# A change to a kernel

A Trainium2 kernel in raw Bass. Each change is traced through the code before it is run; then its result is given, and at the end why.

## The inputs

From the reference program:

~~~python
D_MODEL = 1024
BATCH = 1
SEQ = 1024
DEPTH = 2
DEC_BATCH = 8
DEC_SEQ = 1
PAST_LEN = 256
PAGE_SIZE = 128
N_EVEN = (DEPTH + 1) // 2
N_ODD = DEPTH // 2
MIX_WIDTH = D_MODEL
A_WIDTH = MIX_WIDTH // 2
A_GROUPS = 4
A_GROUP_DIM = A_WIDTH // A_GROUPS
A_CHUNK = 128
B_HEADS = 4
B_HEAD_DIM = (MIX_WIDTH // 2) // B_HEADS
B_WIDTH = B_HEADS * B_HEAD_DIM
B_CONV = 4
B_CHUNK = 64
C_HEADS = 8
C_HEAD_DIM = MIX_WIDTH // (2 * C_HEADS)
C_VDIM = 2 * C_HEAD_DIM
C_QBLOCK = 128
D_FF = ((8 * D_MODEL // 3 + 127) // 128) * 128
FFN_CONV = 3
EPS = 1e-6
EVEN_IN = 2 * A_WIDTH + 4 * B_WIDTH + 2 * B_HEADS
EVEN_SPLITS = [A_WIDTH, 2 * A_WIDTH, 2 * A_WIDTH + 3 * B_WIDTH, 2 * A_WIDTH + 4 * B_WIDTH, 2 * A_WIDTH + 4 * B_WIDTH + B_HEADS]
ODD_IN = 3 * MIX_WIDTH
kernel_name = "hybrid_gmlp_gdn_diffattn_step"
~~~

The reference program's inputs, by name, type and shape:

~~~text
x_prompt: float32 [1, 1024, 1024]
x_sample: float32 [8, 1, 1024]
cache_k: float32 [1, 20, 128, 8, 2, 64]
cache_v: float32 [1, 20, 128, 8, 128]
page_table: int32 [8, 2]
state_gdn: float32 [1, 8, 4, 128, 128]
state_gdn_conv: float32 [1, 8, 3, 1536]
state_ffn_conv: float32 [2, 8, 2, 2816]
norm_mix_pre: float32 [2, 1024]
norm_mix_post: float32 [2, 1024]
norm_ffn_pre: float32 [2, 1024]
norm_ffn_post: float32 [2, 1024]
w_in_even: float32 [1, 1024, 3080]
a_v_norm: float32 [1, 512]
a_w_s: float32 [1, 4, 128, 128]
a_b_s: float32 [1, 4, 128]
b_conv_w: float32 [1, 4, 1536]
b_a_log: float32 [1, 4]
b_dt_bias: float32 [1, 4]
b_out_norm: float32 [1, 128]
w_out_even: float32 [1, 1024, 1024]
w_in_odd: float32 [1, 1024, 3072]
c_lambda: float32 [1, 4, 64]
c_subln: float32 [1, 128]
w_out_odd: float32 [1, 1024, 1024]
w_ffn_gate: float32 [2, 1024, 2816]
w_ffn_up: float32 [2, 1024, 2816]
w_ffn_conv: float32 [2, 3, 2816]
b_ffn_conv: float32 [2, 2816]
w_ffn_down: float32 [2, 2816, 1024]
~~~

## The kernel

This version passes the check below. Parts that the changes do not touch are left out, as marked.

~~~python
import math
from contextlib import ExitStack
import numpy as np
import concourse.bass as bass
from concourse import mybir
ALU = mybir.AluOpType
ACT = mybir.ActivationFunctionType
F32 = mybir.dt.float32
F32R = mybir.dt.float32r
I32 = mybir.dt.int32
AX_X = mybir.AxisListType.X
P = 128
D = 1024
KD = D // P
PROMPT = 1024
SAMPLES = 8
# ... lines 17 to 23 left out
HEADS_C = 8
EPS = 1e-6
MASKED = -1e30
PAGES = 2
PAST = PAGES * P
# ... lines 29 to 52 left out
    dist = (np.arange(PROMPT) - (PROMPT - P))[None, :] - i[:, None]
# ... lines 54 to 56 left out
    head = (i // SAMPLES) % HEADS_C
# ... lines 58 to 63 left out
    def __init__(self, eng, sem, base=0):
        self.eng, self.sem, self.base, self.n = eng, sem, base, 0
# ... lines 66 to 89 left out
        self.squared, self.split, self.added = sem(name + "_squared"), sem(name + "_split"), sem(name + "_added")
        self.sq, self.sqh, self.sql, self.onesr, self.ps, self.r = sq, sqh, sql, onesr, ps, r
# ... lines 92 to 111 left out
    steps.done(act.activation(out, sums, ACT.Ln, scale=scale, bias=eps_col))
    return act.activation(out, out, ACT.Exp, scale=-0.5)
def stage_load_x(nc, T, x_prompt, x_sample, gains, consts):
    with ExitStack() as ctx:
        sb = lambda n, s, d=F32: ctx.enter_context(nc.sbuf_tensor("ld_" + n, s, d))
        sem = lambda n: nc.alloc_semaphore("ld_" + n)
        xin, xs, grow = sb("xin", [P, 2, D]), sb("xs", [SAMPLES, D]), sb("grow", [8, D])
        const_in, small_in, landed = sem("const_in"), sem("small_in"), [sem("landed0"), sem("landed1")]
        turned, moved = [sem("turned0"), sem("turned1")], [sem("moved0"), sem("moved1")]
        small_turned, prepared = sem("small_turned"), sem("prepared")
        src = x_prompt.rearrange("b (t p) d -> (b t) p d", p=P)
# ... lines 123 to 166 left out
def stage_norm(nc, T, name, post_row, pre_row, x_scratch, want_h=True):
    with ExitStack() as ctx:
        sb = lambda n, s, d=F32: ctx.enter_context(nc.sbuf_tensor(name + n, s, d))
        sem = lambda n: nc.alloc_semaphore(name + n)
# ... lines 171 to 245 left out
            def _(pool):
                for k in range(KD if want_h else 0):
                    pool.wait_ge(hi_done, k + 1)
                    pool.tensor_tensor(T.hl[:, k, :], sq[:, k % 2, :], T.hh[:, k, :], ALU.subtract).then_inc(lo_done, 1)
            @block.tensor
            def _(pe):
                if post:
                    for k in range(KD):
                        ss1.tensor(pe, k, k == 0, k == KD - 1)
                for k in range(KD if want_h else 0):
                    ss2.tensor(pe, k, k == 0, k == KD - 1)
def stage_project(nc, T, name, w, m_tiles, out_scratch=None, tail=None):
    BODY = 4
    n_iter = m_tiles // BODY
    with ExitStack() as ctx:
        sb = lambda n, s, d=F32: ctx.enter_context(nc.sbuf_tensor(name + n, s, d))
        sem = lambda n: nc.alloc_semaphore(name + n)
# ... lines 263 to 280 left out
                def load(i):
                    for b in range(2):
                        sp.wait_ge(lo[2 * b + 1], i)
                        sp.dma_start(raw[b], wk[:, :, bass.ds((2 * i + b) * 256, 256)]).then_inc(landed[b], 16)
                def store(j, i):
                    if out_scratch is not None:
                        sp.wait_ge(moved[j], i + 1)
                        sp.dma_start(rows[bass.ds(BODY * i + j, 1), :, :].rearrange("a p n -> p (a n)"),
                                     out[:, j % 2, :]).then_inc(stored[j], 16)
# ... lines 290 to 365 left out
def stage_ffn(nc, T, name, layer, w_gate, w_up, w_down, w_conv, b_conv, state, out_prompt, out_sample):
    ROWS = 2 * SAMPLES + 4
    with ExitStack() as ctx:
        sb = lambda n, s, d=F32: ctx.enter_context(nc.sbuf_tensor(name + n, s, d))
        sem = lambda n: nc.alloc_semaphore(name + n)
# ... lines 371 to 380 left out
        rows_in, turned, prm_done = sem("rows_in"), sem("turned"), sem("prm_done")
# ... lines 382 to 397 left out
            def _(sp):
                for b in range(SAMPLES):
                    sp.dma_start(rows[2 * b:2 * b + 2, :], state[layer, b]).then_inc(rows_in, 16)
                sp.dma_start(rows[2 * SAMPLES:2 * SAMPLES + 3, :], w_conv).then_inc(rows_in, 16)
                sp.dma_start(rows[2 * SAMPLES + 3:ROWS, :], b_conv).then_inc(rows_in, 16)
# ... lines 403 to 410 left out
            def _(dve):
                dve.memset(gate[:, 0:2], 0.0)
                dve.wait_ge(turned, 1)
                dve.tensor_copy(prm[:], T.ps[:, 6, 0:FT * ROWS].rearrange("p (t r) -> p t r", r=ROWS)).then_inc(prm_done, 1)
# ... lines 415 to 433 left out
                def split(s, g):
                    act.wait_ge(landed[s % 2], 16 * g + 16)
                    act.wait_ge(made[s], g)
                    act.activation(slot_h[s], raws[s % 2][:, :, P * (s // 2):P * (s // 2) + P],
                                   ACT.Copy).then_inc(hi[s], 1)
# ... lines 439 to 473 left out
                def split(s, g):
                    pool.wait_ge(hi[s], g + 1)
                    pool.tensor_tensor(slot_l[s], raws[s % 2][:, :, P * (s // 2):P * (s // 2) + P], slot_h[s],
                                              ALU.subtract).then_inc(lo[s], 1)
# ... lines 478 to 591 left out
            def _(pe):
                for t in range(FT):
                    ins = pe.transpose(flat[:, P * t:P * t + P], last[:, t, :], T.ident)
                ins.then_inc(keep_turned, 1)
            @block.vector
            def _(dve):
                dve.wait_ge(keep_turned, 1)
                dve.tensor_copy(kept_rows, flat[:, 0:FF]).then_inc(keep_moved, 1)
# ... lines 600 to 607 left out
    T = Trunk()
    sb = lambda n, s, d=F32: ctx.enter_context(nc.sbuf_tensor(n, s, d))
    T.ps = ctx.enter_context(nc.psum_tensor("ps", [P, 8, 512], F32))
    T.wraw, T.wh, T.wl = sb("wraw", [P, 6144]), sb("wh", [P, 6144], F32R), sb("wl", [P, 6144], F32R)
    T.con, T.onesr, T.eps = sb("con_sb", [P, 512]), sb("onesr", [P, P], F32R), sb("eps", [P, 1])
    T.ident = T.con[:, C_ID:C_ID + P]
    T.one = sb("one", [P, 1])
    T.gain = sb("gain", [P, KD, 8])
    T.acc = sb("acc", [P, KD, TOK])
# ... lines 617 to 619 left out
        self.ctx, self.nc, self.T, self.name = ExitStack(), nc, T, name
    def __enter__(self):
        self.T.hh = self.ctx.enter_context(self.nc.sbuf_tensor(self.name + "hi", [P, KD, TOK], F32R))
        self.T.hl = self.ctx.enter_context(self.nc.sbuf_tensor(self.name + "lo", [P, KD, TOK], F32R))
# ... lines 624 to 634 left out
            def _(act):
                for k in range(KD):
                    act.activation(T.hh[:, k, :], T.acc[:, k, :], ACT.Copy).then_inc(hi, 1)
            @block.vector
            def _(dve):
                for k in range(KD):
                    dve.wait_ge(hi, k + 1)
                    dve.tensor_tensor(T.hl[:, k, :], T.acc[:, k, :], T.hh[:, k, :], ALU.subtract).then_inc(lo, 1)
def stage_gmlp(nc, T, proj, v_gain, w_s, b_s, chunk_v):
    G = 4
    with ExitStack() as ctx:
        sb = lambda n, s, d=F32: ctx.enter_context(nc.sbuf_tensor("ga_" + n, s, d))
        sem = lambda n: nc.alloc_semaphore("ga_" + n)
        u, v, rstd = sb("u", [P, G, TOK]), sb("v", [P, G, TOK]), sb("rstd", [P, TOK])
        vt, mixed = sb("vt", [P, 2, G, P]), sb("mixed", [P, 2, G, P])
        wn, wt, bias = sb("wn", [P, G, P]), sb("wt", [P, G, P]), sb("bias", [P, G, P])
        w00, gain, incl = sb("w00", [P, G]), sb("gain", [P, G]), T.con[:, C_INCL:C_INCL + P]
        sm, cv = sb("sm", [P, G, SAMPLES]), sb("cv", [SAMPLES, G * P])
# ... lines 653 to 656 left out
        v_in, u_in, par_in, out_done = sem("v_in"), sem("u_in"), sem("par_in"), sem("out_done")
        v_act, u_act, rstd_done, act_own = sem("v_act"), sem("u_act"), sem("rstd_done"), sem("act_own")
        normed, w_turned, w_masked = sem("normed"), sem("w_turned"), sem("w_masked")
        turned, vt_moved, mixed_made, mix_moved = sem("turned"), sem("vt_moved"), sem("mixed_made"), sem("mix_moved")
# ... lines 661 to 754 left out
def head_norms(nc, T, name, tiles, scale, factor, after=None):
    n = len(tiles)
    with ExitStack() as ctx:
        sb = lambda s_, s, d=F32: ctx.enter_context(nc.sbuf_tensor(name + s_, s, d))
        sem = lambda s_: nc.alloc_semaphore(name + s_)
# ... lines 760 to 765 left out
        rooted, scaled, act_own = sem("rooted"), sem("scaled"), sem("act_own")
# ... lines 767 to 802 left out
def stage_conv_b(nc, T, proj, qkv, gates, w_conv, state, a_log, dt_bias, consts, out_prompt, out_sample):
    M = 3 * HEADS_B
    TAPS = 4
    ROWS = (TAPS - 1) * SAMPLES + TAPS
    KEEP = TAPS - 1 + SAMPLES
    W = M * P
    with ExitStack() as ctx:
        sb = lambda n, s, d=F32: ctx.enter_context(nc.sbuf_tensor("cb_" + n, s, d))
        sem = lambda n: nc.alloc_semaphore("cb_" + n)
# ... lines 812 to 819 left out
        rows_in, turned, prm_done, gates_in = sem("rows_in"), sem("turned"), sem("prm_done"), sem("gates_in")
# ... lines 821 to 824 left out
        mt = proj.rearrange("(m p) n -> m p n", p=P)
# ... lines 826 to 910 left out
            def _(act):
                with act.Fori(0, M // 2) as i:
                    for r in range(2):
                        act.wait_ge(conved, 2 * i + r + 1)
                        act.activation(one(qkv, 2 * i + r), conv[:, r, :], ACT.Silu).then_inc(silued, 1)
# ... lines 916 to 919 left out
            def _(pe):
                for t in range(M):
                    ins = pe.transpose(flat[:, P * t:P * t + P], last[:, t, :], T.ident)
                ins.then_inc(k_turned, 1)
            @block.vector
            def _(dve):
                dve.wait_ge(k_turned, 1)
                dve.tensor_copy(kept_rows, flat[:, 0:W]).then_inc(k_moved, 1)
# ... lines 928 to 934 left out
def stage_delta(nc, T, qkv, gates, consts, state_out):
    H = HEADS_B
    LV = 7
    with ExitStack() as ctx:
        sb = lambda n, s, d=F32: ctx.enter_context(nc.sbuf_tensor("gd_" + n, s, d))
        sem = lambda n: nc.alloc_semaphore("gd_" + n)
        masks, sel, cap = sb("masks", [P, LV, P]), sb("sel", [64, 8, P]), sb("cap", [P, P])
        tiles, rows = sb("tiles", [P, 3 * H, P]), sb("rows", [64, P])
# ... lines 943 to 946 left out
        bank = [T.ps[:, n, :].rearrange("p (h n) -> p h n", h=H) for n in range(8)]
# ... lines 948 to 952 left out
        staged, gates_spread, kv_turned, kk_made = sem("staged"), sem("gates_spread"), sem("kv_turned"), sem("kk_made")
# ... lines 954 to 960 left out
        o_made, o_moved, s_made, s_updated = sem("o_made"), sem("o_moved"), sem("s_made"), sem("s_updated")
# ... lines 962 to 964 left out
            def _(sp):
                sp.dma_start(masks[:], consts[:, C_LEVEL:C_LEVEL + LV * P].rearrange("p (l n) -> p l n", l=LV)
                             ).then_inc(con_in, 16)
                sp.dma_start(sel[:], consts[0:64, C_SEL:C_SEL + 8 * P].rearrange("p (l n) -> p l n", l=8)
                             ).then_inc(con_in, 16)
            @block.vector
            def _(dve):
                dve.memset(state[:], 0.0)
                dve.tensor_scalar(cap[:], T.con[:, C_INCL:C_INCL + P], -MASKED, MASKED, ALU.mult, ALU.add
                                  ).then_inc(cap_done, 1)
                dve.wait_ge(con_in, 32)
        with nc.Block() as block:
# ... lines 977 to 1035 left out
            def _(dve):
                with dve.Fori(0, NCHUNK) as c:
                    steps = Steps(dve, dve_own, 1 * c)
                    dve.wait_ge(s_made, c)
                    cols = bass.ds(P * c, P)
# ... lines 1041 to 1116 left out
            def _(sp):
                sp.wait_ge(s_updated, H * NCHUNK)
                sp.dma_start(state_out.rearrange("h d e -> d h e"), state[:]).then_inc(out_done, 16)
                sp.wait_ge(out_done, 16)
def stage_delta_sample(nc, T, qkv, gates, consts, state_in, state_out):
    H, B = HEADS_B, SAMPLES
    J = H * B
    with ExitStack() as ctx:
        sb = lambda n, s, d=F32: ctx.enter_context(nc.sbuf_tensor("gs_" + n, s, d))
        sem = lambda n: nc.alloc_semaphore("gs_" + n)
        sel, st, kq = sb("sel", [64, 8, P]), sb("st", [P, J, P]), sb("kq", [P, J, 2])
        beta, a, qk, prod, u, o, vs, srows = (sb(n, [P, J]) for n in "beta a qk prod u o vs srows".split())
        kt, ut = sb("kt", [J, P]), sb("ut", [J, P])
# ... lines 1130 to 1132 left out
        turned, ud_done, outer, st_new, out_done = sem("turned"), sem("ud_done"), sem("outer"), sem("st_new"), sem("out_done")
        with nc.Block() as block:
# ... lines 1135 to 1166 left out
            def _(act):
                act.wait_ge(spread, 1)
                act.activation(a[:], T.ps[:, 1, J:2 * J], ACT.Exp).then_inc(a_done, 1)
            @block.vector
            def _(dve):
# ... lines 1172 to 1193 left out
                dve.tensor_copy(kt[:], T.ps[0:J, 3, 0:P]).then_inc(ud_done, 1)
                steps.done(dve.tensor_copy(ut[:], T.ps[0:J, 3, P:2 * P]))
                dve.tensor_tensor(ud, over(ut[:], J), per_column(T.ident[0:J, 0:J], P), ALU.mult).then_inc(ud_done, 1)
                for half in range(2):
                    for n in range(16):
                        j = 16 * half + n
                        dve.wait_ge(outer, 4 * half + n // 4 + 1)
                        dve.scalar_tensor_tensor(out=st[:, j, :], in0=st[:, j, :], scalar=a[:, j:j + 1],
                                                 in1=T.ps[:, 4 + n // 4, P * (n % 4):P * (n % 4) + P],
                                                 op0=ALU.mult, op1=ALU.add).then_inc(st_new, 1)
def stage_gate_z(nc, T, proj, g_out):
    H = HEADS_B
    with ExitStack() as ctx:
# ... lines 1207 to 1211 left out
            def _(sp):
                sp.dma_start(z[:], proj.rearrange("(m p) n -> p m n", p=P)[:, 20:24, :]).then_inc(z_in, 16)
                sp.dma_start(gain[:], g_out.rearrange("(a b) -> a b", b=1)).then_inc(z_in, 16)
            @block.scalar
            def _(act):
                act.wait_ge(z_in, 32)
                act.activation(z[:], z[:], ACT.Silu).then_inc(zs, 1)
        head_norms(nc, T, "gz", [T.acc[:, H + h, :] for h in range(H)], 1.0 / P, lambda k: gain[:], lambda k: z[:, k, :])
# ... lines 1220 to 1232 left out
def stage_lambda(nc, T, nlam, subln_cols, subln_rows, c_lambda, c_subln):
    with ExitStack() as ctx:
        sem = lambda n: nc.alloc_semaphore("lm_" + n)
        lq = ctx.enter_context(nc.sbuf_tensor("lm_lq", [P, 4, 64], F32))
        pr = ctx.enter_context(nc.sbuf_tensor("lm_pr", [P, 2, 64], F32))
        sm = ctx.enter_context(nc.sbuf_tensor("lm_sm", [P, 2], F32))
        par_in, own, exped = sem("par_in"), sem("own"), sem("exped")
        with nc.Block() as block:
            @block.sync
            def _(sp):
                sp.dma_start(lq[:], c_lambda.rearrange("a d -> (a d)").partition_broadcast(P)).then_inc(par_in, 16)
                sp.dma_start(subln_rows, c_subln.partition_broadcast(P)).then_inc(par_in, 16)
                sp.dma_start(subln_cols, c_subln.rearrange("(a b) -> a b", b=1)).then_inc(par_in, 16)
            @block.vector
            def _(dve):
                steps = Steps(dve, own)
                dve.wait_ge(par_in, 48)
                steps.note(dve.tensor_scalar(subln_rows, subln_rows, 1.0 - LAM_INIT, None, ALU.mult))
                steps.note(dve.tensor_scalar(subln_cols, subln_cols, 1.0 - LAM_INIT, None, ALU.mult))
                steps.done(dve.tensor_tensor(pr[:], lq[:, 0:4:2, :], lq[:, 1:4:2, :], ALU.mult))
                steps.note(dve.tensor_reduce(sm[:], pr[:], AX_X, ALU.add))
                dve.wait_ge(exped, 1)
                dve.scalar_tensor_tensor(out=nlam, in0=sm[:, 1:2], scalar=-LAM_INIT, in1=sm[:, 0:1], op0=ALU.add,
                                         op1=ALU.subtract)
            @block.scalar
            def _(act):
                act.wait_ge(own, 4)
                act.activation(sm[:], sm[:], ACT.Exp).then_inc(exped, 1)
def stage_attention(nc, T, proj, consts, nlam, subln_rows, k_out, v_out):
# ... lines 1262 to 1286 stand in the diff
        w_turned, wt_moved, av_made, o_moved, squared = (sem(n) for n in "w_turned wt_moved av_made o_moved squared".split())
        logged, rooted, normed = sem("logged"), sem("rooted"), sem("normed")
        mt = proj.rearrange("(m p) n -> m p n", p=P)
# ... lines 1290 to 1295 stand in the diff
            def _(sp):
                sp.dma_start(dist[:], consts[:, C_DIST:C_DIST + PROMPT]).then_inc(con_in, 16)
                sp.dma_start(slope[:], consts[:, C_SLOPE:C_SLOPE + H]).then_inc(con_in, 16)
                sp.dma_start(half[:], consts[:, C_HALF:C_HALF + 2]).then_inc(con_in, 16)
            @block.vector
            def _(dve):
                dve.wait_ge(con_in, 48)
                dve.tensor_scalar(half[:], half[:], 64.0 ** -0.5, None, ALU.mult).then_inc(half_done, 1)
        with nc.Block() as block:
            @block.sync
            def _(sp):
# ... lines 1307 to 1468 stand in the diff
    N_POOL = cache_k.shape[0]
    with ExitStack() as ctx:
        sb = lambda n, s, d=F32: ctx.enter_context(nc.sbuf_tensor("as_" + n, s, d))
        sem = lambda n: nc.alloc_semaphore("as_" + n)
        xs = sb("xs", [P, 3 * H, B])
        xrows, qrow, qm = sb("xrows", [B, 3 * D]), sb("qrow", [B, D]), sb("qm", [B, D])
        table = sb("table", [1, B * PAGES], I32)
        page, prod, qb = sb("page", [P, PAGES, D]), sb("prod", [P, PAGES, D]), sb("qb", [P, D])
        sc, scp = sb("sc", [P, PAGES, B, 2 * H]), sb("scp", [P, PAGES, P])
        sbias, half, pair = sb("sbias", [P, PAST + 1]), sb("half", [P, 2]), sb("pair", [P, J])
        s, pn, pq = sb("s", [P, PAST + 1]), sb("pn", [P, 2, J]), sb("pq", [P, J])
        mx, sm, wcol = sb("mx", [P, 2]), sb("sm", [P, 2]), sb("wcol", [P, P])
        wk, wb, av, sq, rs = sb("wk", [P, PAGES, J]), sb("wb", [P, PAGES, H]), sb("av", [P, H, B]), sb("sq", [P, J]), sb("rs", [P, J])
        x_in, con_in, r_turned, r_moved, out_done = (sem(n) for n in "x_in con_in r_turned r_moved out_done".split())
        qm_done, qb_made, qb_moved, page_in, multiplied, reduced = (sem(n) for n in "qm_done qb_made qb_moved page_in multiplied reduced".split())
        own, t_made, s_moved, exped, p_turned, wc_done, wn_made = (sem(n) for n in "own t_made s_moved exped p_turned wc_done wn_made".split())
        v_in, wb_done, o_made, o_moved, own2, ss_made, rooted, act_own = (sem(n) for n in "v_in wb_done o_made o_moved own2 ss_made rooted act_own".split())
        ptab = sem("ptab")
        def load_page(sp, cache, dst, i, signal):
            for j in range(PAGES):
                n = sp.value_load(table[0:1, bass.ds(PAGES * i + j, 1)], min_val=0, max_val=N_POOL - 1)
                sp.dma_start(dst[:, j, :], cache[bass.ds(n, 1), :, :].rearrange("a p n -> p (a n)")).then_inc(signal, 16)
        with nc.Block() as block:
            @block.sync
            def _(sp):
# ... lines 1494 to 1496 left out
                sp.dma_start(half[:], consts[:, C_HALF:C_HALF + 2]).then_inc(con_in, 16)
# ... lines 1498 to 1504 left out
            def _(pe):
                pe.wait_ge(x_in, 16)
                flat = T.ps[0:B, 0:6, :].rearrange("r b n -> r (b n)")
                for m in range(3 * H):
                    ins = pe.transpose(flat[:, P * m:P * m + P], xs[:, m, :], T.ident)
# ... lines 1510 to 1517 left out
        with nc.Block() as block:
            @block.sync
            def _(sp):
                with sp.Fori(0, B) as b:
                    sp.wait_ge(multiplied, PAGES * b)
                    load_page(sp, cache_k, page, b, page_in)
            @block.vector
            def _(dve):
                with dve.Fori(0, B) as b:
                    dve.wait_ge(qb_made, b)
                    dve.tensor_scalar(qm[:], qrow[:], T.ident[0:B, bass.ds(b, 1)], None, ALU.mult).then_inc(qm_done, 1)
                    for j in range(PAGES):
                        dve.wait_ge(multiplied, PAGES * b + j + 1)
                        dve.tensor_reduce(sc[:, j, bass.ds(b, 1), :].rearrange("p a m -> p (a m)"),
                                          prod[:, j, :].rearrange("p (m d) -> p m d", d=64), AX_X, ALU.add
# ... lines 1533 to 1543 left out
            def _(act):
                with act.Fori(0, B) as b:
                    act.wait_ge(qb_made, b + 1)
                    act.wait_ge(multiplied, PAGES * b)
                    act.activation(qb[:], T.ps[:, 0:2, :].rearrange("p a n -> p (a n)"), ACT.Copy).then_inc(qb_moved, 1)
# ... lines 1549 to 1582 left out
            def _(act):
                act.wait_ge(s_moved, 1)
                act.activation(s[:], s[:], ACT.Exp, bias=mx[:, 1:2], accum_out=sm[:, 0:1]).then_inc(exped, 1)
# ... lines 1586 to 1599 left out
            def _(sp):
                with sp.Fori(0, B) as b:
                    sp.wait_ge(o_made, b)
                    load_page(sp, cache_v, page, b, v_in)
# ... lines 1604 to 1636 left out
            def _(pe):
                pe.wait_ge(own2, 3)
                pe.matmul(T.ps[:, 4, 0:J], T.con[:, C_ONE:C_ONE + P], sq[:], start=True, stop=True).then_inc(ss_made, 1)
            @block.scalar
            def _(act):
                steps = Steps(act, act_own)
                act.wait_ge(ss_made, 1)
                rsqrt_of(act, steps, rs[:], T.ps[:, 4, 0:J], 1.0 / P, T.eps[:]).then_inc(rooted, 1)
def mixer_odd(nc, T, proj, ins, outs, consts):
    with ExitStack() as ctx:
        nlam = ctx.enter_context(nc.sbuf_tensor("nlam", [P, 1], F32))
        cols = ctx.enter_context(nc.sbuf_tensor("subln_cols", [P, 1], F32))
        rows = ctx.enter_context(nc.sbuf_tensor("subln_rows", [P, P], F32))
# ... lines 1650 to 1657 left out
def stage_output(nc, T, y_prompt, y_sample):
    with ExitStack() as ctx:
        sb = lambda n, s, d=F32: ctx.enter_context(nc.sbuf_tensor("out_" + n, s, d))
        sem = lambda n: nc.alloc_semaphore("out_" + n)
        y, ys = sb("y", [P, 2, D]), sb("ys", [SAMPLES, D])
        turned, moved, stored, s_stored = sem("turned"), sem("moved"), [sem("stored0"), sem("stored1")], sem("s_stored")
        dst = y_prompt.rearrange("b (t p) d -> (b t) p d", p=P)
# ... lines 1665 to 1703 left out
        T = open_trunk(nc, ctx)
# ... lines 1705 to 1746 left out
    arrays, ins, outs = {}, {}, {}
# ... lines 1748 to 1750 left out
        ins[name] = nc.dram_tensor(f"in_{name}", a.shape, mybir.dt.from_np(a.dtype), kind="ExternalInput").ap()
# ... lines 1752 to 1758 left out
~~~

## The check

Each version is built for the chip and then run in the instruction-level simulator with its race detector on. The run must end, and the outputs must be finite and agree with the reference within bounds. A version can fail by a data race, a semaphore race, a deadlock, NaN or inf, wrong values, a read of memory that it has not written, or a refusal by the build. The simulator fills memory that was never written with NaN and refuses most reads of bytes that still belong to an earlier tile.

## Change 1, to the kernel above

~~~diff
--- before.py
+++ after.py
@@ -1262,25 +1262,41 @@
     H, NQ = HEADS_C, NCHUNK
     spans = [(i + 1) * P for i in range(NQ)]
     parts = [1 if s <= 512 else 2 for s in spans]
+    LEAD = 4
+    def ahead(h, p, i, d, more):
+        n = i + d
+        if n < 0 or (n >= NQ and not more):
+            return None
+        return (h, p, n) if n < NQ else (h + 1, 1 - p, n - NQ)
+    def run_heads(eng, start, head):
+        start()
+        with eng.Fori(0, H // 2 - 1) as j:
+            head(2 * j, 0, True)
+            head(2 * j + 1, 1, True)
+        head(H - 2, 0, True)
+        head(H - 1, 1, False)
     with ExitStack() as ctx:
         sb = lambda n, s, d=F32: ctx.enter_context(nc.sbuf_tensor("at_" + n, s, d))
         sem = lambda n: nc.alloc_semaphore("at_" + n)
         qin, kin, vin = (sb(n, [P, PROMPT]) for n in ("qin", "kin", "vin"))
-        kh, kl = (T.wh[:, n * PROMPT:(n + 1) * PROMPT] for n in range(2))
-        qh = [T.wh[:, (2 + c) * PROMPT:(3 + c) * PROMPT] for c in range(2)]
-        ql = [T.wl[:, c * PROMPT:(c + 1) * PROMPT] for c in range(2)]
-        vt, kt = sb("vt", [P, NQ, P]), sb("kt", [P, NQ, P])
-        dist, bias = sb("dist", [P, PROMPT]), sb("bias", [P, PROMPT])
+        split = lambda p, n: (T.wh, T.wl)[p][:, n * PROMPT:(n + 1) * PROMPT]
+        kh, kl = [split(p, 0) for p in range(2)], [split(p, 1) for p in range(2)]
+        qh = [[split(p, 2 + c) for c in range(2)] for p in range(2)]
+        ql = [[split(p, 4 + c) for c in range(2)] for p in range(2)]
+        vt, kt = sb("vt", [P, 2, NQ, P]), sb("kt", [P, NQ, P])
+        dist = sb("dist", [P, PROMPT])
+        bias = T.wraw[:, 0:2 * PROMPT].rearrange("p (r n) -> p r n", r=2)
+        w = T.wraw[:, 2 * PROMPT:4 * PROMPT].rearrange("p (r n) -> p r n", r=2)
+        wt = T.wraw[:, 4 * PROMPT:6 * PROMPT].rearrange("p (r t e) -> p r t e", r=2, e=P)
         slope, half = sb("slope", [P, H]), sb("half", [P, 2])
-        s = T.wraw[:, 0:4 * PROMPT].rearrange("p (r c n) -> p r c n", r=2, c=2)
-        w, wt = sb("w", [P, 2, PROMPT]), sb("wt", [P, 2, NQ, P])
-        o, junk = sb("o", [P, NQ, P]), sb("junk", [P, P])
-        mx, nmx, sm, rc = (sb(n, [P, 2, 2]) for n in ("mx", "nmx", "sm", "rc"))
-        ms = sb("ms", [P, NQ])
+        s = sb("s", [P, 4, 2, PROMPT])
+        o, junk = sb("o", [P, 2, NQ, P]), sb("junk", [P, P])
+        mx, nmx, sm, rc = (sb(n, [P, 4, 2]) for n in ("mx", "nmx", "sm", "rc"))
+        ms = sb("ms", [P, 2, NQ])
         con_in, half_done, seen = sem("con_in"), sem("half_done"), sem("seen")
         q_in, k_in, v_in = sem("q_in"), sem("k_in"), sem("v_in")
         q_hi, q_lo, k_hi, k_lo, bias_done = sem("q_hi"), sem("q_lo"), sem("k_hi"), sem("k_lo"), sem("bias_done")
-        turned, taken = sem("turned"), sem("taken")
+        kv_turned, kv_taken, o_turned, o_taken = sem("kv_turned"), sem("kv_taken"), sem("o_turned"), sem("o_taken")
         v_stored, k_stored = sem("v_stored"), sem("k_stored")
         scored, maxed, negated, exped = sem("scored"), sem("maxed"), sem("negated"), sem("exped")
         inverted, coefs, w_first, weighted = sem("inverted"), sem("coefs"), sem("w_first"), sem("weighted")
@@ -1290,6 +1306,7 @@
         k_rows = k_out.rearrange("(t p) (h e) -> h p t e", p=P, e=P)
         v_rows = v_out.rearrange("(t p) (h e) -> h p t e", p=P, e=P)
         scores = lambda c, i: T.ps[:, 2 * c:2 * c + parts[i], 0:spans[i] // parts[i]]
+        av = T.ps[:, 6, 0:P]
         fold = lambda ap, i: ap[:, 0:spans[i]].rearrange("p (a n) -> p a n", a=parts[i])
         with nc.Block() as block:
             @block.sync
@@ -1307,162 +1324,263 @@
                 def load(h):
                     sp.wait_ge(q_lo, 2 * h)
                     sp.dma_start(qin[:], mt[bass.ds(h, 1), :, 0:PROMPT].rearrange("a p n -> p (a n)")).then_inc(q_in, 16)
-                    sp.wait_ge(turned, 6 * h)
+                    sp.wait_ge(kv_turned, 4 * h)
                     sp.wait_ge(k_lo, h)
+                    sp.dma_start(kin[:], mt[bass.ds(h + H, 1), :, 0:PROMPT].rearrange("a p n -> p (a n)")).then_inc(k_in, 16)
                     sp.dma_start(vin[:], mt[bass.ds(h + 2 * H, 1), :, 0:PROMPT].rearrange("a p n -> p (a n)")).then_inc(v_in, 16)
-                    sp.dma_start(kin[:], mt[bass.ds(h + H, 1), :, 0:PROMPT].rearrange("a p n -> p (a n)")).then_inc(k_in, 16)
-                def store(h):
-                    sp.wait_ge(taken, 6 * h + 2)
-                    sp.dma_start(v_rows[bass.ds(h, 1), :, :, :].rearrange("a p t e -> p (a t) e"), vt[:]).then_inc(v_stored, 16)
-                    sp.wait_ge(taken, 6 * h + 4)
+                def store(h, p):
+                    sp.wait_ge(kv_taken, 4 * h + 2)
+                    sp.dma_start(v_rows[bass.ds(h, 1), :, :, :].rearrange("a p t e -> p (a t) e"), vt[:, p]).then_inc(v_stored, 16)
+                    sp.wait_ge(kv_taken, 4 * h + 4)
                     sp.dma_start(k_rows[bass.ds(h, 1), :, :, :].rearrange("a p t e -> p (a t) e"), kt[:]).then_inc(k_stored, 16)
-                load(0)
-                with sp.Fori(0, H - 1) as h:
-                    store(h)
-                    load(h + 1)
-                store(H - 1)
+                def head(h, p, more):
+                    store(h, p)
+                    if more:
+                        load(h + 1)
+                run_heads(sp, lambda: load(0), head)
                 sp.wait_ge(v_stored, 16 * H)
                 sp.wait_ge(k_stored, 16 * H)
             @block.tensor
             def _(pe):
-                with pe.Fori(0, H) as h:
-                    def turn(n, tiles):
-                        pe.wait_ge(taken, 6 * h + n)
-                        for j, x in enumerate(tiles):
-                            ins = pe.transpose(T.ps[:, 7, P * j:P * j + P], x, T.ident)
-                        ins.then_inc(turned, 1)
-                    def score(i):
-                        if i >= 1:
-                            pe.wait_ge(maxed, 2 * NQ * h + 2 * i)
-                        width = spans[i] // parts[i]
-                        for c in range(2):
-                            for part in range(parts[i]):
-                                cols = slice(part * width, (part + 1) * width)
-                                for n, (a, b) in enumerate(((qh[c], kh), (qh[c], kl), (ql[c], kh))):
-                                    ins = pe.matmul(T.ps[:, 2 * c + part, 0:width], a[:, P * i:P * i + P], b[:, cols],
-                                                    start=n == 0, stop=n == 2)
-                            ins.then_inc(scored, 1)
-                    pe.wait_ge(v_in, 16 * h + 16)
-                    pe.wait_ge(k_in, 16 * h + 16)
+                def turn_kv(h, n, outputs_before):
+                    pe.wait_ge((v_in, v_in, k_in, k_in)[n], 16 * h + 16)
+                    pe.wait_ge(kv_taken, 4 * h + n)
+                    if outputs_before is not None:
+                        pe.wait_ge(o_taken, outputs_before)
+                    src = (vin, kin)[n // 2]
+                    for j in range(4):
+                        t = 4 * (n % 2) + j
+                        ins = pe.transpose(T.ps[:, 7, P * j:P * j + P], src[:, P * t:P * t + P], T.ident)
+                    ins.then_inc(kv_turned, 1)
+                def turn_output(h, p, n, kv_before):
+                    pe.wait_ge(normed, NQ * h + 4 * n + 4)
+                    pe.wait_ge(o_taken, 2 * h + n)
+                    pe.wait_ge(kv_taken, kv_before)
+                    for j in range(4):
+                        ins = pe.transpose(T.ps[:, 7, P * j:P * j + P], o[:, p, 4 * n + j, :], T.ident)
+                    ins.then_inc(o_turned, 1)
+                def score(h, p, i):
+                    if i == 0:
+                        pe.wait_ge(q_lo, 2 * h + 2)
+                        pe.wait_ge(k_lo, h + 1)
+                    pe.wait_ge(maxed, 2 * NQ * h + 2 * i)
+                    width = spans[i] // parts[i]
+                    for c in range(2):
+                        for part in range(parts[i]):
+                            cols = slice(part * width, (part + 1) * width)
+                            for n, (a, b) in enumerate(((qh[p][c], kh[p]), (qh[p][c], kl[p]), (ql[p][c], kh[p]))):
+                                ins = pe.matmul(T.ps[:, 2 * c + part, 0:width], a[:, P * i:P * i + P], b[:, cols],
+                                                start=n == 0, stop=n == 2)
+                        ins.then_inc(scored, 1)
+                def turn_weights(h, p, i):
+                    pe.wait_ge(weighted, NQ * h + i + 1)
+                    pe.wait_ge(wt_moved, NQ * h + i)
+                    for t in range(i + 1):
+                        ins = pe.transpose(T.ps[:, 4 + t // 4, P * (t % 4):P * (t % 4) + P],
+                                           w[:, i % 2, P * t:P * t + P], T.ident)
+                    ins.then_inc(w_turned, 1)
+                def times_values(h, p, i):
+                    pe.wait_ge(wt_moved, NQ * h + i + 1)
+                    pe.wait_ge(o_moved, NQ * h + i)
+                    if i == 0:
+                        pe.wait_ge(kv_taken, 4 * h + 2)
+                    for t in range(i + 1):
+                        ins = pe.matmul(av, wt[:, i % 2, t, :], vt[:, p, t, :], start=t == 0, stop=t == i)
+                    ins.then_inc(av_made, 1)
+                def step(h, p, i, more):
+                    if i >= 0:
+                        times_values(h, p, i)
+                    for f, d in ((turn_weights, 1), (score, LEAD)):
+                        tile = ahead(h, p, i, d, more)
+                        if tile is not None:
+                            f(*tile)
+                def head(h, p, more):
+                    for i in range(NQ):
+                        step(h, p, i, more)
+                        n = {0: 0, 1: 1, 4: 2, 5: 3}.get(i)
+                        if more and n is not None:
+                            turn_kv(h + 1, n, 2 * h if p == 0 or n >= 2 else 2 * (h - 1))
+                        if p == 1 and i in (2, 3):
+                            turn_output(h - 1, 0, i - 2, 4 * (h + 1) + (2 if more else 0))
+                    if p == 1:
+                        for n in range(2):
+                            turn_output(h, 1, n, 4 * (h + 1) + (4 if more else 0))
+                def start():
                     for n in range(4):
-                        src = (vin, kin)[n // 2]
-                        turn(n, [src[:, P * t:P * t + P] for t in range(4 * (n % 2), 4 * (n % 2) + 4)])
-                    pe.wait_ge(q_lo, 2 * h + 2)
-                    pe.wait_ge(k_lo, h + 1)
-                    pe.wait_ge(maxed, 2 * NQ * h)
-                    score(0)
-                    for i in range(NQ):
-                        if i + 1 < NQ:
-                            score(i + 1)
-                        pe.wait_ge(weighted, NQ * h + i + 1)
-                        pe.wait_ge(wt_moved, NQ * h + i)
-                        for t in range(i + 1):
-                            ins = pe.transpose(T.ps[:, 4 + t // 4, P * (t % 4):P * (t % 4) + P],
-                                               w[:, i % 2, P * t:P * t + P], T.ident)
-                        ins.then_inc(w_turned, 1)
-                        pe.wait_ge(wt_moved, NQ * h + i + 1)
-                        pe.wait_ge(o_moved, NQ * h + i)
-                        for t in range(i + 1):
-                            ins = pe.matmul(T.ps[:, 6, 0:P], wt[:, i % 2, t, :], vt[:, t, :], start=t == 0, stop=t == i)
-                        ins.then_inc(av_made, 1)
-                    for n in range(2):
-                        pe.wait_ge(normed, NQ * h + NQ)
-                        turn(4 + n, [o[:, t, :] for t in range(4 * n, 4 * n + 4)])
+                        turn_kv(0, n, None)
+                    for i in range(-LEAD, 0):
+                        step(0, 0, i, True)
+                run_heads(pe, start, head)
             @block.scalar
             def _(act):
-                with act.Fori(0, H) as h:
+                def split_q(h, p):
                     act.wait_ge(q_in, 16 * h + 16)
-                    act.wait_ge(scored, 2 * NQ * h)
                     for c in range(2):
-                        act.activation(qh[c], qin[:], ACT.Copy, scale=half[:, c:c + 1]).then_inc(q_hi, 1)
+                        act.activation(qh[p][c], qin[:], ACT.Copy, scale=half[:, c:c + 1]).then_inc(q_hi, 1)
+                def split_k(h, p):
                     act.wait_ge(k_in, 16 * h + 16)
-                    act.activation(kh, kin[:], ACT.Copy).then_inc(k_hi, 1)
-                    act.wait_ge(maxed, 2 * NQ * h)
-                    act.activation(bias[:], dist[:], ACT.Copy, scale=slope[:, bass.ds(h, 1)]).then_inc(bias_done, 1)
-                    act.wait_ge(v_stored, 16 * h)
-                    act.wait_ge(k_stored, 16 * h)
+                    act.activation(kh[p], kin[:], ACT.Copy).then_inc(k_hi, 1)
+                def make_bias(h, p):
+                    act.activation(bias[:, p, :], dist[:], ACT.Copy, scale=slope[:, bass.ds(h, 1)]).then_inc(bias_done, 1)
+                def take_kv(h, p, n):
+                    act.wait_ge(kv_turned, 4 * h + n + 1)
+                    dst = (vt[:, p], kt)[n // 2]
+                    act.activation(dst[:, 4 * (n % 2):4 * (n % 2) + 4, :], T.ps[:, 7, :].rearrange("p (t e) -> p t e", t=4),
+                                   ACT.Copy).then_inc(kv_taken, 1)
+                def exponentials(h, p, i):
+                    act.wait_ge(negated, NQ * h + i + 1)
+                    for c in range(2):
+                        x = s[:, i % 4, c, 0:spans[i]]
+                        act.activation(x, x, ACT.Exp, bias=nmx[:, i % 4, c:c + 1],
+                                       accum_out=sm[:, i % 4, c:c + 1]).then_inc(exped, 1)
+                def square(h, p, i):
+                    act.wait_ge(o_moved, NQ * h + i + 1)
+                    act.wait_ge(squared, NQ * h + i)
+                    if i == 0:
+                        act.wait_ge(normed, NQ * h if p == 0 else NQ * (h - 1))
+                    act.activation(junk[:], o[:, p, i, :], ACT.Square, accum_out=ms[:, p, i:i + 1]).then_inc(squared, 1)
+                def take_weights(h, p, i):
+                    act.wait_ge(w_turned, NQ * h + i + 1)
+                    act.wait_ge(av_made, NQ * h + max(i - 1, 0))
+                    for b in range(i // 4 + 1):
+                        n = min(4, i + 1 - 4 * b)
+                        ins = act.activation(wt[:, i % 2, 4 * b:4 * b + n, :],
+                                             T.ps[:, 4 + b, 0:P * n].rearrange("p (t e) -> p t e", t=n), ACT.Copy)
+                    ins.then_inc(wt_moved, 1)
+                def step(h, p, i, more):
+                    tile = ahead(h, p, i, 2, more)
+                    if tile is not None:
+                        exponentials(*tile)
+                    tile = ahead(h, p, i, 1, more)
+                    if tile is not None:
+                        take_weights(*tile)
+                    if i >= 0:
+                        square(h, p, i)
+                def root(h, p):
+                    act.wait_ge(squared, NQ * h + NQ)
+                    act.activation(ms[:, p, :], ms[:, p, :], ACT.Ln, scale=1.0 / P, bias=T.eps[:]).then_inc(logged, 1)
+                    act.wait_ge(logged, h + 1)
+                    act.activation(ms[:, p, :], ms[:, p, :], ACT.Exp, scale=-0.5).then_inc(rooted, 1)
+                def take_output(h, n):
+                    act.wait_ge(o_turned, 2 * h + n + 1)
+                    act.activation(T.acc[:, bass.ds(h, 1), 512 * n:512 * n + 512].rearrange("p a n -> p (a n)"),
+                                   T.ps[:, 7, :], ACT.Copy).then_inc(o_taken, 1)
+                def head(h, p, more):
+                    for i in range(NQ):
+                        step(h, p, i, more)
+                        if more and i == 0:
+                            act.wait_ge(v_stored, 16 * h)
+                            act.wait_ge(scored, 2 * NQ * h)
+                            split_q(h + 1, 1 - p)
+                        if p == 1 and i == 0:
+                            root(h - 1, 0)
+                        if more and i == 1:
+                            split_k(h + 1, 1 - p)
+                        if more and i == 2:
+                            act.wait_ge(maxed, 2 * NQ * h)
+                            make_bias(h + 1, 1 - p)
+                        n = {0: 0, 1: 1, 4: 2, 5: 3}.get(i)
+                        if more and n is not None:
+                            if n == 2:
+                                act.wait_ge(k_stored, 16 * h + 16)
+                            take_kv(h + 1, 1 - p, n)
+                        if p == 1 and i in (2, 3):
+                            take_output(h - 1, i - 2)
+                    if p == 1:
+                        root(h, 1)
+                        for n in range(2):
+                            take_output(h, n)
+                def start():
+                    split_q(0, 0)
+                    split_k(0, 0)
+                    make_bias(0, 0)
                     for n in range(4):
-                        act.wait_ge(turned, 6 * h + n + 1)
-                        act.activation((vt, kt)[n // 2][:, 4 * (n % 2):4 * (n % 2) + 4, :],
-                                       T.ps[:, 7, :].rearrange("p (t e) -> p t e", t=4), ACT.Copy).then_inc(taken, 1)
-                    def exponentials(i):
-                        act.wait_ge(negated, NQ * h + i + 1)
-                        for c in range(2):
-                            x = s[:, i % 2, c, 0:spans[i]]
-                            act.activation(x, x, ACT.Exp, bias=nmx[:, i % 2, c:c + 1],
-                                           accum_out=sm[:, i % 2, c:c + 1]).then_inc(exped, 1)
-                    exponentials(0)
-                    for i in range(NQ):
-                        if i + 1 < NQ:
-                            exponentials(i + 1)
-                        act.wait_ge(w_turned, NQ * h + i + 1)
-                        for b in range(i // 4 + 1):
-                            n = min(4, i + 1 - 4 * b)
-                            ins = act.activation(wt[:, i % 2, 4 * b:4 * b + n, :],
-                                                 T.ps[:, 4 + b, 0:P * n].rearrange("p (t e) -> p t e", t=n), ACT.Copy)
-                        ins.then_inc(wt_moved, 1)
-                        act.wait_ge(av_made, NQ * h + i + 1)
-                        act.wait_ge(o_moved, NQ * h + i + 1)
-                        act.wait_ge(squared, NQ * h + i)
-                        act.activation(junk[:], o[:, i, :], ACT.Square, accum_out=ms[:, i:i + 1]).then_inc(squared, 1)
-                    act.wait_ge(squared, NQ * h + NQ)
-                    act.activation(ms[:], ms[:], ACT.Ln, scale=1.0 / P, bias=T.eps[:]).then_inc(logged, 1)
-                    act.wait_ge(logged, h + 1)
-                    act.activation(ms[:], ms[:], ACT.Exp, scale=-0.5).then_inc(rooted, 1)
-                    for n in range(2):
-                        act.wait_ge(turned, 6 * h + 5 + n)
-                        act.activation(T.acc[:, bass.ds(h, 1), 512 * n:512 * n + 512].rearrange("p a n -> p (a n)"),
-                                       T.ps[:, 7, :], ACT.Copy).then_inc(taken, 1)
-            @block.vector
-            def _(dve):
-                with dve.Fori(0, H) as h:
+                        take_kv(0, 0, n)
+                    for i in range(-LEAD, 0):
+                        step(0, 0, i, True)
+                run_heads(act, start, head)
+            @block.vector
+            def _(dve):
+                def split_q(h, p):
                     for c in range(2):
                         dve.wait_ge(q_hi, 2 * h + c + 1)
-                        dve.scalar_tensor_tensor(out=ql[c], in0=qin[:], scalar=half[:, c:c + 1], in1=qh[c],
+                        dve.scalar_tensor_tensor(out=ql[p][c], in0=qin[:], scalar=half[:, c:c + 1], in1=qh[p][c],
                                                  op0=ALU.mult, op1=ALU.subtract).then_inc(q_lo, 1)
-                    def maxima(i):
-                        if i == 0:
-                            dve.wait_ge(bias_done, h + 1)
-                        for c in range(2):
-                            dve.wait_ge(scored, 2 * NQ * h + 2 * i + c + 1)
-                            dve.sem_inc(seen, 1)
-                            dve.tensor_tensor_reduce(fold(s[:, i % 2, c, :], i), scores(c, i), fold(bias[:, PROMPT - spans[i]:], i), 1.0,
-                                                     -3e38, ALU.add, ALU.max, mx[:, i % 2, c:c + 1]).then_inc(maxed, 1)
-                        dve.wait_ge(maxed, 2 * NQ * h + 2 * i + 2)
-                        dve.tensor_scalar(nmx[:, i % 2, :], mx[:, i % 2, :], -1.0, None, ALU.mult).then_inc(negated, 1)
-                    maxima(0)
-                    for i in range(NQ):
-                        dve.wait_ge(exped, 2 * NQ * h + 2 * i + 2)
-                        dve.reciprocal(rc[:, i % 2, :], sm[:, i % 2, :]).then_inc(inverted, 1)
-                        dve.wait_ge(inverted, NQ * h + i + 1)
-                        dve.tensor_scalar(rc[:, i % 2, 1:2], rc[:, i % 2, 1:2], nlam, None, ALU.mult).then_inc(coefs, 1)
-                        if i + 1 < NQ:
-                            maxima(i + 1)
-                        dve.wait_ge(w_first, NQ * h + i + 1)
-                        dve.wait_ge(coefs, NQ * h + i + 1)
-                        x = w[:, i % 2, 0:spans[i]]
-                        dve.scalar_tensor_tensor(out=x, in0=s[:, i % 2, 1, 0:spans[i]], scalar=rc[:, i % 2, 1:2], in1=x,
-                                                 op0=ALU.mult, op1=ALU.add).then_inc(weighted, 1)
-                        dve.wait_ge(av_made, NQ * h + i + 1)
-                        dve.tensor_copy(o[:, i, :], T.ps[:, 6, 0:P]).then_inc(o_moved, 1)
+                def weigh(h, p, i):
+                    dve.wait_ge(w_first, NQ * h + i + 1)
+                    x = w[:, i % 2, 0:spans[i]]
+                    dve.scalar_tensor_tensor(out=x, in0=s[:, i % 4, 1, 0:spans[i]], scalar=rc[:, i % 4, 1:2], in1=x,
+                                             op0=ALU.mult, op1=ALU.add).then_inc(weighted, 1)
+                def maxima(h, p, i):
+                    if i == 0:
+                        dve.wait_ge(bias_done, h + 1)
+                    for c in range(2):
+                        dve.wait_ge(scored, 2 * NQ * h + 2 * i + c + 1)
+                        dve.sem_inc(seen, 1)
+                        dve.tensor_tensor_reduce(fold(s[:, i % 4, c, :], i), scores(c, i),
+                                                 fold(bias[:, p, PROMPT - spans[i]:], i), 1.0,
+                                                 -3e38, ALU.add, ALU.max, mx[:, i % 4, c:c + 1]).then_inc(maxed, 1)
+                    dve.wait_ge(maxed, 2 * NQ * h + 2 * i + 2)
+                    dve.tensor_scalar(nmx[:, i % 4, :], mx[:, i % 4, :], -1.0, None, ALU.mult).then_inc(negated, 1)
+                def coefficients(h, p, i):
+                    dve.wait_ge(exped, 2 * NQ * h + 2 * i + 2)
+                    dve.reciprocal(rc[:, i % 4, :], sm[:, i % 4, :]).then_inc(inverted, 1)
+                    dve.wait_ge(inverted, NQ * h + i + 1)
+                    dve.tensor_scalar(rc[:, i % 4, 1:2], rc[:, i % 4, 1:2], nlam, None, ALU.mult).then_inc(coefs, 1)
+                def take_output(h, p, i):
+                    dve.wait_ge(av_made, NQ * h + i + 1)
+                    if i == 0:
+                        dve.wait_ge(o_turned, 2 * h if p == 0 else 2 * (h - 1))
+                    dve.tensor_copy(o[:, p, i, :], av).then_inc(o_moved, 1)
+                def norm(h, p):
                     dve.wait_ge(rooted, h + 1)
                     dve.wait_ge(o_moved, NQ * h + NQ)
                     for i in range(NQ):
-                        dve.scalar_tensor_tensor(out=o[:, i, :], in0=o[:, i, :], scalar=ms[:, i:i + 1], in1=subln_rows,
-                                                 op0=ALU.mult, op1=ALU.mult).then_inc(normed, 1)
+                        dve.scalar_tensor_tensor(out=o[:, p, i, :], in0=o[:, p, i, :], scalar=ms[:, p, i:i + 1],
+                                                 in1=subln_rows, op0=ALU.mult, op1=ALU.mult).then_inc(normed, 1)
+                def step(h, p, i, more):
+                    for f, d in ((weigh, 1), (maxima, 3), (coefficients, 2)):
+                        tile = ahead(h, p, i, d, more)
+                        if tile is not None:
+                            f(*tile)
+                    if i >= 0:
+                        take_output(h, p, i)
+                def head(h, p, more):
+                    for i in range(NQ):
+                        step(h, p, i, more)
+                        if more and i == 1:
+                            split_q(h + 1, 1 - p)
+                        if p == 1 and i == 1:
+                            norm(h - 1, 0)
+                    if p == 1:
+                        norm(h, 1)
+                def start():
+                    split_q(0, 0)
+                    for i in range(-LEAD, 0):
+                        step(0, 0, i, True)
+                run_heads(dve, start, head)
             @block.gpsimd
             def _(pool):
-                with pool.Fori(0, H) as h:
+                def split_k(h, p):
                     pool.wait_ge(k_hi, h + 1)
-                    pool.tensor_tensor(kl, kin[:], kh, ALU.subtract).then_inc(k_lo, 1)
+                    pool.tensor_tensor(kl[p], kin[:], kh[p], ALU.subtract).then_inc(k_lo, 1)
+                def first(h, p, i):
+                    pool.wait_ge(coefs, NQ * h + i + 1)
+                    pool.wait_ge(w_turned, NQ * h + (i - 1 if i else 0))
+                    pool.tensor_tensor(w[:, i % 2, 0:spans[i]], s[:, i % 4, 0, 0:spans[i]],
+                                       rc[:, i % 4, 0:1].to_broadcast([P, spans[i]]), ALU.mult).then_inc(w_first, 1)
+                def head(h, p, more):
                     for i in range(NQ):
-                        pool.wait_ge(coefs, NQ * h + i + 1)
-                        if i >= 2:
-                            pool.wait_ge(w_turned, NQ * h + i - 1)
-                        else:
-                            pool.wait_ge(w_turned, NQ * h)
-                        pool.tensor_tensor(w[:, i % 2, 0:spans[i]], s[:, i % 2, 0, 0:spans[i]],
-                                           rc[:, i % 2, 0:1].to_broadcast([P, spans[i]]), ALU.mult).then_inc(w_first, 1)
+                        tile = ahead(h, p, i, 2, more)
+                        if tile is not None:
+                            first(*tile)
+                        if more and i == 2:
+                            split_k(h + 1, 1 - p)
+                def start():
+                    split_k(0, 0)
+                    for i in range(2):
+                        first(0, 0, i)
+                run_heads(pool, start, head)
 def stage_attention_sample(nc, T, proj, consts, nlam, subln_cols, cache_k, cache_v, page_table, k_out, v_out):
     H, B = HEADS_C, SAMPLES
     J = H * B
~~~

### Trace

1. Hunks in order.
 - Setup: adds LEAD=4, `ahead`, `run_heads`. kh/kl/qh/ql become two sets, parity 0 in T.wh and parity 1 in T.wl. vt, o, ms and bias gain a parity slot. s goes to four slots in its own SBUF. bias, w and wt move into T.wraw. `turned`/`taken` split into kv_ and o_ pairs.
 - `av` names bank 6.
 - SP: load reordered, vt[:, p] stored.
 - PE, ACT, DVE, Pool: rewritten as a software pipeline over the tile number g = 8h+i.

2. Space and views. T.wraw holds bias 0:2048, w 2048:4096, wt 4096:6144, which ends exactly at 6144. `split(p, n)` with n up to 5 ends at 6144 too. New SBUF: s +32 KiB, vt +4, o +4; removed: bias 4, w 8, wt 8. That is +20 KiB. Visible trunk is 72 + 2 + 0.5 + about 32.5 KiB, and the stage about 69 KiB, roughly 176 of 208. kh and qh stay F32R and w/wt stay F32, so the matmul operand types are unchanged. Pool touches only SBUF.

3. The prologue by hand. PE i=-4..-1: score 0, 1, 2, then turn_weights 0 and score 3. DVE: maxima 0; maxima 1, coef 0; weigh 0, maxima 2, coef 1. ACT: exp 0; exp 1, take_weights 0. Pool: first 0, 1. Score 1 waits maxed>=2 (maxima 0); score 3 waits maxed>=6 (maxima 2). DVE's weigh 0 needs w_first 1, which needs coefs 1, made one step before. It starts.

4. Middle trip, step k. PE: times_values(k), turn_weights(k+1), score(k+4). DVE: weigh(k+1), maxima(k+3), coef(k+2), take_output(k). ACT: exp(k+2), take_weights(k+1), square(k). Pool: first(k+2). turn(k+1) needs weigh(k+1), which needs first(k+1) from Pool step k-1. score(k+4) needs maxima(k+3), whose scores came in PE step k-1. coef(k+2) needs exp(k+2), whose negated came in DVE step k-1. There is no cycle. At i=0 Pool waits w_turned>=8h, that is turn(g-1), issued in PE step g-2 behind weigh(g-1); it closes.

5. Can s slot g%4 be overwritten early? maxima(g+4) follows weigh(g) on DVE, and weigh(g) waited w_first g+1, so Pool's read of s and rc is over. The same path frees rc. nmx and sm are freed by coef(g)'s `exped` and `inverted` waits. weigh dropped its `coefs` wait, but Pool waited for coefs before w_first, so the order carries over.

6. w, wt and the PSUM banks. first(g) waits w_turned>=g-1, so turn(g-2) has read the slot. take_weights(g) waits av_made>=g-1, or g at i=0. Banks 0-3: score(g) waits maxed>=2g. Banks 4-5: turn(g) waits wt_moved>=g. Bank 6: times_values(g) waits o_moved>=g. No pair of engines meets in a bank.

7. Bank 7 carries both kv and output transposes. For p=1, i=0,1 use kv 0,1 with o_taken>=2(h-1); i=2,3 use outputs of h-1 with kv_taken>=4(h+1)+2; i=4,5 use kv 2,3 with o_taken>=2h. After the head, outputs of h wait kv_taken>=4(h+1)+4. ACT drains in that same order. For h=7 the waits are kv_taken>=32, the exact total. Both transfers are ordered.

8. Parity buffers. ACT at i=0 waits scored>=16h before writing qh[1-p]; DVE and Pool inherit that through q_hi and k_hi. bias[1-p] waits maxed>=16h. ms: for p=0 normed>=8h, for p=1 normed>=8(h-1), which covers norm(h-2). o: o_turned>=2h or 2(h-1), likewise enough. norm(h-1,0) at i=1 waits rooted>=h, and ACT roots at i=0. turn_output at i=2 follows. No stall.

9. Loads. q waits q_lo, k and v wait kv_turned>=4h and k_lo>=h. Each next load on q_in, k_in or v_in is issued only after consumers of the previous one finished, so each of these semaphores has a single DMA in flight.

10. Stores. k(h) on k_stored is issued after kv_taken>=4h+4; ACT reached n=2 of head h only after `act.wait_ge(k_stored, 16 * h + 16)` evaluated in head h-1, that is k_stored>=16h. One k store in flight.
 For v: SP issues v(h) after `sp.wait_ge(kv_taken, 4 * h + 2)`. ACT makes those two increments in head h-1 at i=0 and 1, behind `act.wait_ge(v_stored, 16 * h)` evaluated there as 16(h-1). Does anything finish v(h-1) before v(h) is issued?

11. With numbers. v(0) is issued at kv_taken>=2, in the prologue. ACT head 0, i=0 waits v_stored>=0, which holds at once. It takes kv 0,1 of head 1 into vt[:,1] and brings kv_taken to 6. SP meanwhile waited q_lo>=2, kv_turned>=4 and k_lo>=1, none about v_stored, and issues v(1). Both v(0) and v(1) add 16 to v_stored, and SP waits for no v_stored between them.

12. Head 1, i=0: ACT waits v_stored>=16, meaning v(0) is out of vt[:,0], then take_kv(2) overwrites vt[:,0]. If both were in flight, that 16 could be made of increments of v(1) with only part of v(0)'s. The Trainium skill's DMA page states that completion is not FIFO per issuing engine, and that two DMAs in flight on one semaphore let such a wait pass early. The old code waited v_stored>=16h before any take of head h, so one store was in flight; the second vt slot moved that wait a head later while keeping one semaphore. The same waits occur at every later head. The `landed` and `stored` streams in the printed kernel share no semaphore between slots.

13. A data consequence, take_kv writing vt[:,0] under a still running v(0), would hang on the same early wait; the ambiguity of the wait would be the primary fault. Values would likely be right in an ordinary schedule, since a whole head separates store and reuse.

14. Weighing: no deadlock, no bank conflict, and space and operands are legal. The one place for which the trace found no order is v_stored, with increments from v(h-1) and v(h). The forecast is a semaphore race at `act.wait_ge(v_stored, 16 * h)` in head 1. The doubt is whether the check treats stores of one queue as ordered.

Verdict before the run: it fails with a semaphore race (chance of passing: 27 in 100).

### Result

The version passed the check.

## Why change 1 passed

A near version failed with a data race:

~~~text
PsumBankConflict: PSUM bank conflict (core 0): DVE READ(ps) and the earlier Activation READ(ps) both use PSUM bank 6, partitions 0-31, and nothing orders them: the earlier instruction is Activation instruction #528 and engine DVE is only synchronized with Activation instructions through #527.
Prior Instruction I-7040 : ACT Activation wait:S[at_normed]>=R[Activation_tmp_7028] out=[dt.float32@at_junk_set:[[128, 128], [1, 128]], dt.float32@at_ms_set:[[16, 128], [1, 1]]] in=[dt.float32@ps_set+3072:[[4096, 128], [1, 128]], 0, 1, 0] func=ActivationFunctionType.Square  update:S[at_squared]++1
[cut]
~~~

From that version to this one (the hunks that bear on the fault; one other is left out):

~~~diff
--- before.py
+++ after.py
@@ -1307,5 +1307,5 @@
         v_rows = v_out.rearrange("(t p) (h e) -> h p t e", p=P, e=P)
         scores = lambda c, i: T.ps[:, 2 * c:2 * c + parts[i], 0:spans[i] // parts[i]]
-        av = lambda i: T.ps[:, 6, P * (i % 2):P * (i % 2) + P]
+        av = T.ps[:, 6, 0:P]
         fold = lambda ap, i: ap[:, 0:spans[i]].rearrange("p (a n) -> p a n", a=parts[i])
         with nc.Block() as block:
@@ -1383,9 +1383,8 @@
                     pe.wait_ge(wt_moved, NQ * h + i + 1)
                     pe.wait_ge(o_moved, NQ * h + i)
-                    pe.wait_ge(squared, NQ * h + i)
                     if i == 0:
                         pe.wait_ge(kv_taken, 4 * h + 2)
                     for t in range(i + 1):
-                        ins = pe.matmul(av(i), wt[:, i % 2, t, :], vt[:, p, t, :], start=t == 0, stop=t == i)
+                        ins = pe.matmul(av, wt[:, i % 2, t, :], vt[:, p, t, :], start=t == 0, stop=t == i)
                     ins.then_inc(av_made, 1)
                 def step(h, p, i, more):
@@ -1436,12 +1435,12 @@
                                        accum_out=sm[:, i % 4, c:c + 1]).then_inc(exped, 1)
                 def square(h, p, i):
-                    act.wait_ge(av_made, NQ * h + i + 1)
+                    act.wait_ge(o_moved, NQ * h + i + 1)
                     act.wait_ge(squared, NQ * h + i)
                     if i == 0:
                         act.wait_ge(normed, NQ * h if p == 0 else NQ * (h - 1))
-                    act.activation(junk[:], av(i), ACT.Square, accum_out=ms[:, p, i:i + 1]).then_inc(squared, 1)
+                    act.activation(junk[:], o[:, p, i, :], ACT.Square, accum_out=ms[:, p, i:i + 1]).then_inc(squared, 1)
                 def take_weights(h, p, i):
                     act.wait_ge(w_turned, NQ * h + i + 1)
-                    act.wait_ge(av_made, NQ * h + i)
+                    act.wait_ge(av_made, NQ * h + max(i - 1, 0))
                     for b in range(i // 4 + 1):
                         n = min(4, i + 1 - 4 * b)
@@ -1533,5 +1532,5 @@
                     if i == 0:
                         dve.wait_ge(o_turned, 2 * h if p == 0 else 2 * (h - 1))
-                    dve.tensor_copy(o[:, p, i, :], av(i)).then_inc(o_moved, 1)
+                    dve.tensor_copy(o[:, p, i, :], av).then_inc(o_moved, 1)
                 def norm(h, p):
                     dve.wait_ge(rooted, h + 1)
~~~

The closest call was PSUM bank 6, which `av_made` hands from PE to its readers. In the near version both readers of a tile waited for `av_made` and neither waited for the other's read of that tile: ACT's Square of `av(i)` and DVE's `tensor_copy(o[:, p, i, :], av(i))`. The message names that pair, Square #528 and a DVE read of bank 6, with DVE synchronized only through #527. Two columns of `av(i)` cannot help, since the PSUM page makes the unit bank × quadrant, reads against reads included.

Here `act.wait_ge(o_moved, NQ * h + i + 1)` precedes Square, which reads `o[:, p, i, :]` in SBUF. DVE is bank 6's only reader, and PE rewrites the bank after `pe.wait_ge(o_moved, NQ * h + i)`, so PE needs no `squared` wait. `norm` rewrites `o` only after `rooted`, which follows every `squared`. For i >= 1 the shorter `av_made` wait still covers the matmul two tiles back, the last reader of that `wt` slot; at i = 0 it covers all earlier tiles.

The run reported nothing on `v_stored`. The DMA page says two DMAs in flight on one semaphore can meet a wait early. Why the checker accepts it is not shown; likely it treats these two stores as ordered.

The trace in hindsight. Steps 10 to 14 made `act.wait_ge(v_stored, 16 * h)` the verdict. The counts are right: `v(1)` can be issued at `kv_taken` 6, and SP waits for no `v_stored` before it. What was assumed is that nothing orders `v(0)` before `v(1)`. Both stores leave the same SP queue, and `kv_taken` 6 lies behind PE's `v_in` wait for a load that SP issued on that queue after `v(0)`. The printed code does not show the checker's rule, and step 14 voiced that doubt without lowering the forecast enough.

The passing version does share `v_stored` between its stores.

Step 6 closed bank 6 with PE's `o_moved` wait alone and said no engines meet there. The conclusion holds, but it never listed the readers or said that Square reads `o`, behind `o_moved`. The `o_moved` wait and the `o` operand in `square` are the lines that remove the failing version's fault. The space, parity and bank 7 counts stand.

To carry over. When a pipeline rewrite moves a consumer of a PSUM result, list every engine that reads the bank and find the wait between each pair, reads included. For a semaphore shared by two DMAs, follow every wait before the second is issued to see whether both can be in flight.
